# A change to a kernel

A Trainium2 kernel in raw Bass. Each change is traced through the code before it is run; then its result is given, and at the end why.

## The inputs

From the reference program:

~~~python
D_MODEL = 1024
BATCH = 1
SEQ = 256
DEPTH = 1
HEAD_DIM = 64
N_HEADS_DIL = 8
N_HEADS_MOBA = 8
N_HEADS_SELF = N_HEADS_DIL + N_HEADS_MOBA
DIL_WIDTH = N_HEADS_DIL * HEAD_DIM
MOBA_WIDTH = N_HEADS_MOBA * HEAD_DIM
MIX_WIDTH = DIL_WIDTH + MOBA_WIDTH
DILATION_PAIRS = ((128, 1), (512, 4), (2048, 16))
MOBA_BLOCK = 256
MOBA_TOPK = 3
MOBA_QCHUNK = 16
N_BUCKETS = 32
MAX_DISTANCE = 2048
N_MEM = 256
N_HEADS_MEM = 4
HEAD_DIM_MEM = D_MODEL // N_HEADS_MEM
D_FF = 2816
CONV_WIDTH = 3
EPS = 1e-6
NEG_INF = -1e30
DEPTH_2 = 2
GRID_W = 64
CTX_LEN = 256
N_Q_HEADS = 8
N_KV_HEADS = 2
GQA_GROUP = N_Q_HEADS // N_KV_HEADS
HEAD_DIM_2 = 128
ATTN_WIDTH = N_Q_HEADS * HEAD_DIM_2
KV_WIDTH = N_KV_HEADS * HEAD_DIM_2
ROPE_THETA = 10000.0
ROPE_FREQS = HEAD_DIM_2 // 4
Q_BLOCK = 128
ATTN_SCALE = 1.0 / math.sqrt(HEAD_DIM_2)
GMLP_WIDTH = D_MODEL
GMLP_GROUPS = 4
GMLP_GROUP_DIM = GMLP_WIDTH // GMLP_GROUPS
CHUNK = 128
CONV_WIDTH_2 = D_MODEL
CONV_KERNEL = 31
N_BRANCHES = 3
def setup_inputs(seed=0):
    out = dict(first_inputs(seed))
    for name, value in second_inputs(seed + 1).items():
        if name != "x":
            out[name + "_2"] = value
    return out
def setup_inputs(seed=0):
    import zlib
    import numpy as np
    out = dict(_drawn_inputs(seed))
    spreads = {}
    factors = {'g_out_dil': 4.975,
     'g_out_moba': 4.935,
     'g_cross': 8.0,
     'g_mem': 8.0,
     'g_ffn': 4.575,
     'conv_b': 6.783,
     'ctx_2': 2.95,
     'q_norm_g_2': 8.0,
     'k_norm_g_2': 8.0,
     'conv_b_2': 7.782,
     'conv_norm_b_2': 8.0}
    for name, (base, spread) in spreads.items():
        noise = np.random.default_rng([zlib.crc32(name.encode()), seed]).standard_normal(out[name].shape)
        drawn = base * np.exp(spread * noise) if base else spread * noise
        out[name] = __import__('jax').numpy.asarray(drawn.astype(out[name].dtype))
    for name, factor in factors.items():
        out[name] = (out[name] * factor).astype(out[name].dtype)
    return out
~~~

## The kernel

This version passes the check below. Parts that the changes do not touch are left out, as marked.

~~~python
import math
from contextlib import ExitStack
import numpy as np
import concourse.bass as bass
from concourse import mybir
F32 = mybir.dt.float32
F32R = mybir.dt.float32r
I32 = mybir.dt.int32
ALU = mybir.AluOpType
ACT = mybir.ActivationFunctionType
AX = mybir.AxisListType
P = 128
S = 256
D = 1024
KT = D // P
NQ = 4
NW = 512
EPS = 1e-6
# ... lines 19 to 23 left out
NT1 = FF1 // P
# ... lines 25 to 31 left out
LAYERS = 2
class Step:
    def __init__(self, kind, after=None, **args):
        self.kind, self.after = kind, after or {}
        self.of = args.get("of")
        self.l, self.s, self.h, self.g = args.get("l"), args.get("s"), args.get("h"), args.get("g")
        self.c, self.j, self.half = args.get("c"), args.get("j"), args.get("half")
        self.res, self.xn, self.src, self.dst = args.get("res"), args.get("xn"), args.get("src"), args.get("dst")
        self.slot, self.own, self.out = args.get("slot"), args.get("own"), args.get("out")
        self.scale, self.shift, self.imm, self.banks = (args.get(k) for k in ("scale", "shift", "imm", "banks"))
        self.ready, self.wait, self.tab, self.tk = (args.get(k) for k in ("ready", "wait", "tab", "tk"))
        self.rq, self.rk, self.gv, self.gu = (args.get(k) for k in ("rq", "rk", "gv", "gu"))
        self.job, self.taps, self.rb_free = (args.get(k) for k in ("job", "taps", "rb_free"))
        self.tap, self.last = args.get("tap"), args.get("last")
        self.po = args.get("po")
        self.gate, self.first = args.get("gate"), args.get("first")
        self.evac, self.w, self.n0, self.typ = (args.get(k) for k in ("evac", "w", "n0", "typ"))
        self.k0, self.nk, self.cols, self.units, self.aux = (args.get(k) for k in ("k0", "nk", "cols", "units", "aux"))
# ... lines 50 to 71 left out
def make_plan():
    jobs = []
    def job(evac, w, n0, typ, slot, k0=0, nk=KT, n=NW, ready=None, **args):
        units = [[0, 1], [2, 3], [4, 5], [6, 7]] if nk == 8 else [[0, 1], [2, 3], [4], [5]]
        jb = Step("job", evac=evac, w=w, n0=n0, typ=typ, slot=slot, k0=k0, nk=nk, cols=n, units=units,
                             ready=ready or {}, aux=[[], [], [], []], **args)
        jobs.append(jb)
        return jb
    def put(jb, q, kind, **args):
        p = Step(kind, **args)
        jb.aux[q].append(p)
        return p
# ... lines 84 to 87 left out
    def transposed(jb, q, src, slot, ready, scale=None, shift=None, imm=1.0, banks=(0, 1, 2, 3)):
        return put(jb, q, "T", src=src, slot=slot, scale=scale, shift=shift, imm=imm, banks=banks,
                   after={"pe": ready})
    ada = [dict(l=l, c=c) for l in range(LAYERS) for c in range(6 * D // NW)]
    n_ada = [0]
    def ada_job():
# ... lines 94 to 112 stand in the diff
    j_kb = job("cp", "w_in", 2048, "W", 0, ready=u, dst=("RA", 1))
    j_vb = job("cp", "w_in", 2560, "A", 0, ready=u, dst=("Yc", 1))
    a3 = ada_job()
    um = quarters(t_m)
    j_km0 = job("cp", "w_kv", 0, "W", 1, ready=um, dst=("TT", 0))
    j_km1 = job("cp", "w_kv", 512, "W", 1, ready=um, dst=("TT", 1))
    a4 = ada_job()
    j_vm0 = job("cp", "w_kv", 1024, "A", 1, ready=um, dst=("cres", 0))
    j_vm0.after = {"act": [("pn_xn", st_m, 1, 1)]}
    j_vm1 = job("cp", "w_kv", 1536, "A", 1, ready=um, dst=("cres", 1))
    hosts = [j_qb, j_kb, j_vb, a3, j_km0, j_km1, j_vm0, j_vm1]
    srcs = {0: [("cp_done", j_va, 1, 1)], 1: [("cp_done", j_vb, 1, 1)]}
    last = None
    for g in range(8):
        h = hosts[g]
        last = put(h, 0, "ba", g=g, ready=srcs[g // 4])
        put(h, 2, "baT", of=last)
# ... lines 130 to 137 stand in the diff
    y_ready = {0: [("yn_lo", None, 0, 1)], 2: [("yn_lo", None, 0, 2)]}
    j_o0 = job("res", "w_out", 0, "A", 2, ready=y_ready, res="x")
    ada_job()
    j_o1 = job("res", "w_out", 512, "A", 2, res="x")
    def cross_norm(col, jb, wait_job):
        st = put(jb, 0, "pn_stat", res="x", xn="RB",
                 after={"act": [("res_done", wait_job, 1, 1)], "dve": []})
        return transposed(jb, 2, "RB", 0, [("pn_xn", st, 1, 1)], scale=("C1", col))
    t_c = cross_norm(24, ada_job(), j_o1)
    j_q0 = job("cp", "w_q", 0, "W", 0, ready=quarters(t_c), dst=("qT", 0))
    j_q1 = job("cp", "w_q", 512, "W", 0, dst=("qT", 1))
    mh = [ada_job() for _ in range(5)]
    mas = []
    for h in range(HEADS_MEM):
        m = put(mh[h], 0, "ma", h=h, slot=1, ready=[("cp_done", j_q1, 1, 1)])
# ... lines 153 to 155 left out
    j_mo0 = job("res", "w_o", 0, "A", 1, ready={q: [("ma_lo", mas[q], 1, 1)] for q in range(4)}, res="x")
    j_mo1 = job("res", "w_o", 512, "A", 1, res="x")
    put(mh[4], 3, "ctx_load", after={"pool": [("ma_pv", mas[3], 1, 1)]})
    t_f = cross_norm(32, ada_job(), j_mo1)
    def gate_up(c):
        n = min(NW, FF1 - c * NW)
        slot = 1 + (c // 2) % 2
# ... lines 163 to 183 left out
    def prenorm(jb, q, jt, qt, l, s, which, xn, slot, wait=(), po=None):
        st = put(jb, q, "pn_stat", res=s, xn=xn, after={"act": wait, "dve": wait}, po=po)
# ... lines 186 to 190 left out
    def mixer(l, s, t_h, slots, tab=None, kvc=None):
# ... lines 192 to 216 left out
        ba, bg, co = pair(0, "attn", a_), pair(1, "gmlp", b_), pair(2, "conv", b_)
# ... lines 218 to 229 left out
        kv.after = {"act": [("gl_o", gg0, 1, 1)]}
        rk = put(q0, 0, "rk", of=kv, s=s, tab=tab)
        q0.after = {"act": [("rk_done", rk, 1, 1)]}
        tk = put(q1, 2, "tk", of=rk, own=own)
        rq0 = put(q1, 0, "rq", of=q0, s=s, tab=tab)
        q1.after = {"act": [("rq_done", rq0, 1, 1)]}
        tq0 = put(ga1, 0, "tq", of=rq0, banks=(0, 1))
        rq1 = put(gg1, 0, "rq", of=q1, s=s, tab=tab)
        ga1.after = {"act": [("tk_pe", tk, 1, 1)]}
        gg1.after = {"act": [("rq_done", rq1, 1, 1)]}
# ... lines 240 to 261 left out
        ba[0].ready = ba[1].ready = {q: [("at_lo", at[2 * q + 1], 1, 1)] for q in range(NQ)}
# ... lines 263 to 268 left out
        ba[0].after = {"dve": [("sp_done", sp, 1, 1)]}
# ... lines 270 to 295 left out
    def ffn(l, s, host, wait, slot, qs=(0, 1, 2)):
        po = put(host, qs[0], "po", res=s, wait=wait)
# ... lines 298 to 330 left out
    po_c = Step("po", res="c", wait=last_f2)
# ... lines 332 to 337 left out
    kvc = job("kv", "win1", K_OFF, "A", 0, ready=quarters(t_c1), own=0)
    tab = put(f2[6], 0, "tab", l=1, s="x")
    po = put(kvc, 0, "po", res="x", wait=f2[-1])
    t_next = prenorm(kvc, 1, kvc, 3, 1, "x", 0, "RB", 1, po=po)
    J, wo = mixer(1, "x", t_next, (1, 0, 2), tab, kvc)
    f10 = job("relu2", "ff11", 0, "W", 1, c=0, out=0)
    t = ffn(1, "x", f10, wo[1], 1, (0, 0, 0))
    f1, f2 = mlp_jobs(1, "x", t, (1, 0, 2), f10)
    tail = [Step("po", res="x", wait=f2[-1])]
    count = {}
    frees = dict(cp="cp_done", q="q_cp", kv="kv_cp", res="res_done", gelu="ge_out", glu_a="gl_a", glu_g="gl_th",
                 gate="ga_th", branch="br_out", relu2="r2_relu", acc0="ac_cp", acc="ac_add", accy="y_cp", ycp="y_cp",
                 cgate="cg_cp", up="up_mul", ada="ad_cp")
    bank = {}
    def number(x, kind):
        x.n = count.get(kind, 0)
        count[kind] = x.n + 1
    def use(p, banks, after):
        p.bank_free = {b: bank[b] for b in banks if b in bank}
        for b in banks:
# ... lines 358 to 364 stand in the diff
                p.free, gb_count = gb_reader, gb_count + 1
            elif k in ("final", "gv_norm"):
                p.gb = gb_count
                gb_reader = {"final": ("fin_x", None, 0, 1), "gv_norm": ("gn_done", p, 1, 1)}[k]
            elif k == "T":
# ... lines 370 to 372 left out
            elif k == "pp_c":
                use(p, (3,), ("pp_c4", None, 0, 1))
            elif k == "pp":
                use(p, (0,), ("pp_cols", None, 0, 1))
            elif k == "pp2":
                use(p, (0, 1, 2), ("pp_cols2", None, 0, 1))
            elif k == "toep":
                use(p, (3,), ("tp_r", None, 0, 1))
            elif k == "ba":
                use(p, (0, 1), ("ba_sb", p, 2, 2))
            elif k == "baT":
                use(p, (2, 3), ("ba_pt", p.of, 2, 2))
# ... lines 385 to 391 stand in the diff
                use(p, (1,), ("ma_pt", p.of, 1, 1))
            elif k == "maV":
                use(p, (2,), ("ma_lo", p.of, 1, 1))
            elif k == "modT":
                use(p, (3,), ("mf_c", p.of, 1, 1))
# ... lines 397 to 399 left out
            elif k == "tq":
                use(p, p.banks, ("tq_cp", p, 1, 1))
            elif k == "tk":
                use(p, (2,), ("tk_cp", p, 1, 1))
            elif k == "at":
                use(p, (0, 1), ("at_p", p, 2, 2))
            elif k == "atT":
                use(p, (2, 3), ("at_pt", p.of, 1, 1))
            elif k == "atV":
                use(p, (2,), ("at_lo", p.of, 1, 1))
# ... lines 410 to 440 left out
    for i, jb in enumerate(jobs):
        jb.i = i
        jb.two_back = jobs[i - 2] if i >= 2 else None
# ... lines 444 to 459 left out
def build(nc, A, out):
    jobs, tail = make_plan()
    with ExitStack() as ctx:
        def sb(name, shape, dt=F32):
            return ctx.enter_context(nc.sbuf_tensor(name, shape, dt))
        sem = {n: ctx.enter_context(nc.semaphore(n)) for n in SEMS}
# ... lines 466 to 475 left out
        res = {"x": sb("xres", [P, 2 * D]), "c": sb("cres", [P, 2 * D])}
        RA, RB = sb("RA", [P, 2 * D]), sb("RB", [P, 2 * D])
        qT = sb("qT", [P, 8 * S])
        kvb = sb("kvb", [P, 4, 2 * S])
        Pb, PTb = sb("Pb", [P, 2, 2 * S]), sb("PTb", [P, 4 * S])
        AB = sb("AB", [P, 4 * S])
        GLP = sb("GLP", [P, KT, S + 2 * PAD2])
# ... lines 483 to 485 left out
        ident, ones = sb("ident", [P, P]), sb("ones", [P, P])
        C1, C2, CW = sb("C1", [P, P]), sb("C2", [P, 88]), sb("CW", [P, LAYERS, TAPS2 * KT])
# ... lines 488 to 499 left out
        aps = ctx.enter_context(nc.psum_tensor("aps", [P, 4, NW], F32))
# ... lines 501 to 508 left out
        PR = Yc[:, 0:7 * P].rearrange("p (i c) -> p i c", i=7)
# ... lines 510 to 541 left out
            if len(p.banks) == 4:
                return 1
            return 1 if b in (0, 3) else 3
        block = ctx.enter_context(nc.Block())
        @block.sync
# ... lines 547 to 566 stand in the diff
                        sp.wait_ge(lo_done[q], jb.i)
                    sp.dma_start(part(raw, jb, q), weight(jb, q)).then_inc(loaded[q], 16)
            wait(sp, ev("po_x", tail[0], 2, 2))
            sp.dma_start(out[0].rearrange("(m p) d -> p m d", p=P), rows(res["x"])).then_inc(sem["out_st"], 16)
            sp.wait_ge(sem["out_st"], 16)
        @block.gpsimd
        def _(pool):
            def load(dst, src, name):
                pool.dma_start(dst, src).then_inc(sem[name], 16)
            pool.memset(ident[:], 0.0).then_inc(sem["ident_ready"], 1)
            pool.wait_ge(sem["ident_ready"], 1)
            pool.affine_select(out=ident[:], in_=ident[:], compare_op=ALU.not_equal, fill=1.0, base=0,
                               pattern=[[-1, P]], channel_multiplier=1).then_inc(sem["ident_ready"], 1)
            pool.memset(ones[:], 1.0 / D).then_inc(sem["ones_ready"], 1)
            pool.dma_start(tabT[:], A["rel_bias"].rearrange("h b -> b h"),
                           allow_slow_non_contiguous=True).then_inc(sem["rb_in"], 16)
            load(OH, A["onehot"], "rb_in")
            load(MSK, A["mask"], "rb_in")
# ... lines 585 to 595 left out
            def toep(p):
# ... lines 597 to 604 left out
            def ba(p):
# ... lines 606 to 609 left out
            def ctx_load(p):
                wait(pool, *p.after["pool"])
# ... lines 612 to 630 left out
            def gb(p):
                if p.free:
                    wait(pool, p.free)
# ... lines 634 to 646 left out
            def ws_load(p):
# ... lines 648 to 652 left out
                load(tiles(Pb[:, 0, :], 4), A["gmlp_ws"][p.l].rearrange("g p q -> p g q"), "ws_in")
            stages = dict(wsT=ws_load, toep=toep, ba=ba, ctx_load=ctx_load, modfin=modfin, modT=mod_t, gb=gb, tab=tab)
            for jb in jobs:
                for q in range(NQ):
                    for p in jb.aux[q]:
                        if p.kind in stages:
                            stages[p.kind](p)
                if jb.evac == "ada":
                    wait(pool, ev("ad_cp", jb))
                    pool.dma_start(mod_dram.ap()[jb.l, :, jb.n0:jb.n0 + NW], stage[:]).then_inc(sem["ad_st"], 16)
        @block.tensor
        def _(pe):
            mm = nc.tensor.matmul
            def free(p):
                for e in p.bank_free.values():
                    wait(pe, e)
            def pp_c(p):
                pe.wait_ge(sem["ident_ready"], 2)
                pe.wait_ge(sem["c_in"], 32)
# ... lines 672 to 677 stand in the diff
                free(p)
                pe.wait_ge(sem["pr_in2"], 16 * 16)
                nc.tensor.transpose(aps[:, 0, 0:88], PR[0:88, 1, :], ident[0:88, 0:88])
                for i in range(4):
                    t = nc.tensor.transpose(aps[:, 1 + i // 2, 124 * (i % 2):124 * (i % 2) + 124], PR[0:124, 2 + i, :],
                                            ident[0:124, 0:124])
                t.then_inc(sem["pp_pe2"], 1)
            def toep(p):
                free(p)
                pe.wait_ge(sem["rb_in"], 48)
                mm(aps[0:HEADS1, 3, 0:384], tabT[:], OH, start=True, stop=True).then_inc(sem["tp_pe"], 1)
            def T(p):
                wait(pe, *p.after["pe"])
# ... lines 691 to 699 left out
            def ba(p):
                free(p)
                wait(pe, *p.ready)
# ... lines 703 to 709 left out
            def baT(p):
                free(p)
# ... lines 712 to 716 left out
            def baV(p):
                free(p)
                v = tiles(Yc[:, (p.of.g // 4) * 4 * S:(p.of.g // 4 + 1) * 4 * S], 2)
                for hh in range(2):
# ... lines 721 to 723 left out
                    mm(o, v[:, 0, h * HD1:(h + 1) * HD1], PTb[:, hh * 2 * S:hh * 2 * S + S], start=True, stop=False)
                    t = mm(o[:, P:S], v[:, 1, h * HD1:(h + 1) * HD1], PTb[:, hh * 2 * S + S:hh * 2 * S + S + P],
                           start=False, stop=True)
                t.then_inc(sem["ba_pv"], 1)
            def yn_sum(p):
                pe.wait_ge(sem["ones_ready"], 1)
# ... lines 730 to 736 stand in the diff
                wait(pe, *p.ready)
                for m in range(2):
                    for i in range(2):
                        k = 2 * p.h + i
                        t = mm(aps[:, 0, m * S:(m + 1) * S], qT[:, k * S + m * P:k * S + m * P + P],
                               kmT[:, k // 4, (k % 4) * S:(k % 4) * S + S], start=i == 0, stop=i == 1)
                t.then_inc(sem["ma_s"], 1)
            def maT(p):
                free(p)
# ... lines 746 to 751 left out
            def maV(p):
                free(p)
# ... lines 754 to 829 left out
            def diag_mm(p):
                free(p)
                wait(pe, ev("gl_o", p.job), ev("dg_ready", p.of))
# ... lines 833 to 845 left out
            def ln_var(p):
                free(p)
                wait(pe, ev("ln_sq", p.of))
                ln_sum(p, RB, 3).then_inc(sem["ln_vs"], 1)
            stages = dict(pp_c=pp_c, pp=pp, pp2=pp2, toep=toep, T=T, ba=ba, baT=baT, baV=baV, ynM=yn_sum, ma=ma, maT=maT, maV=maV,
                          modT=mod_t, tq=tq, tk=tk, at=at, atT=atT, atV=atV, spatial=spatial, wsT=ws_t,
                          diag_mm=diag_mm, ln_mu=ln_mu, ln_var=ln_var)
            def unit(jb, q):
                pe.wait_ge(lo_done[q], jb.i + 1)
                wait(pe, *jb.ready.get(q, []))
                if q == 0 and jb.two_back:
                    wait(pe, jb.two_back.free)
                o = psum_job(jb)
                ks = jb.units[q]
                for i, k in enumerate(ks):
                    first, last = q == 0 and i == 0, q == NQ - 1 and i == len(ks) - 1
                    if jb.typ == "C":
                        mm(o[:, 0:NW], chi[:, k, :], whi[:, q, i, :], start=first, stop=False)
                        t = mm(o[:, 0:NW], chi[:, k, :], wlo[:, q, i, :], start=False, stop=last)
                    elif jb.typ == "A":
                        for m in range(2):
                            om = o[:, m * NW:(m + 1) * NW]
                            ah, al = ohi[:, jb.slot, k, m * P:(m + 1) * P], olo[:, jb.slot, k, m * P:(m + 1) * P]
                            mm(om, ah, whi[:, q, i, :], start=first, stop=False)
                            mm(om, ah, wlo[:, q, i, :], start=False, stop=False)
                            t = mm(om, al, whi[:, q, i, :], start=False, stop=last)
                    else:
                        for n in range(jb.cols // P):
                            on = o[:, n * S:(n + 1) * S]
                            wh, wl = whi[:, q, i, n * P:(n + 1) * P], wlo[:, q, i, n * P:(n + 1) * P]
                            mm(on, wh, ohi[:, jb.slot, k, :], start=first and n % 2 == 0, stop=False, skip_group_check=True)
# ... lines 877 to 882 stand in the diff
                        if p.kind in stages:
                            stages[p.kind](p)
                    unit(jb, q)
# ... lines 886 to 891 stand in the diff
                ins.then_inc(sem["act_step"], 1)
                act.wait_ge(sem["act_step"], steps[0])
            def squares(src, junk, line, name):
                for m in range(2):
                    A_(junk[:, m, :], src[:, m, :], ACT.Square, accum_out=st[:, line, m:m + 1]).then_inc(sem[name], 1)
            def pn_stat(p):
                wait(act, *p.after["act"])
                x, junk = rows(res[p.res]), rows(flat[p.xn])
                for m in range(2):
                    if p.po:
                        wait(act, ev("po_x", p.po, 2, m + 1))
                    A_(junk[:, m, :], x[:, m, :], ACT.Square, accum_out=st[:, p.n % 2, m:m + 1]).then_inc(sem["pn_ss"], 1)
            def final(p):
                wait(act, *p.after["act"])
                squares(rows(res["x"]), rows(RB), 4, "fin_ss")
            def T(p):
                if p.scale:
                    wait(act, ("pp_cols", None, 0, 1) if p.scale[0] == "C1" else ("mf_c", None, 0, MODS[p.scale[1:3]] + 1))
                for b in p.banks:
                    wait(act, ev("t_pe", p, 4, b + 1))
                    if p.scale:
                        for i in range(2):
                            k = 2 * b + i
                            t = A_(ohi[:, p.slot, k, :], aps[:, b, i * S:(i + 1) * S], ACT.Identity,
                                   scale=column(p.scale, k), bias=column(p.shift, k) if p.shift else 0.0)
# ... lines 917 to 923 stand in the diff
                d0 = 16 + (p.n % 2) * 16
                for hh in range(2):
                    wait(act, ev("ba_nm", p, 2, hh + 1))
                    for m in range(2):
# ... lines 928 to 931 left out
            def baT(p):
# ... lines 933 to 937 left out
            def baV(p):
                wait(act, ev("ba_pv", p.of))
                A_(RB[:, p.of.g * S:(p.of.g + 1) * S], aps[:, 0, 0:S], ACT.Copy).then_inc(sem["ba_y"], 1)
            def yn_squares(p):
                y = RB[:, p.half * 4 * S:(p.half + 1) * 4 * S]
                act.wait_ge(sem["ba_y"], 4 * (p.half + 1))
# ... lines 944 to 947 left out
                A_(AB[:], y, ACT.Square).then_inc(sem["yn_sq"], 1)
            def yn_hi(p):
                y = RB[:, p.half * 4 * S:(p.half + 1) * 4 * S]
                act.wait_ge(sem["yn_y"], p.half + 1)
                A_(ohi[:, p.slot, 4 * p.half:4 * p.half + 4, :], tiles(y, 4), ACT.Copy).then_inc(sem["yn_hi"], 1)
            def ma(p):
# ... lines 954 to 966 left out
            def maV(p):
                wait(act, ev("ma_pv", p.of))
                A_(ohi[:, p.of.slot, 2 * p.of.h:2 * p.of.h + 2, :], tiles(bank(2), 2), ACT.Copy).then_inc(sem["ma_hi"], 1)
# ... lines 970 to 1005 left out
            def atH(p):
                wait(act, ev("at_pv", p.of))
                A_(ohi[:, p.of.slot, p.of.h, :], aps[:, 2, 0:S], ACT.Copy).then_inc(sem["at_hi"], 1)
# ... lines 1009 to 1011 left out
            def conv0(p):
                wait(act, ev("gl_o", p.job))
# ... lines 1014 to 1017 left out
            def diag(p):
# ... lines 1019 to 1021 left out
                for i in range(4):
                    t = A_(Pb[:, p.n % 2, i * P:(i + 1) * P], ident[:], ACT.Copy,
                           scale=CW[:, p.l, p.tap * KT + 4 + i:p.tap * KT + 5 + i])
                t.then_inc(sem["dg_ready"], 1)
            def ln_mu(p):
                wait(act, ev("ln_d", p), p.rb_free)
                A_(RB[:], Yc[:], ACT.Square).then_inc(sem["ln_sq"], 1)
            def ln_out(p):
                wait(act, ev("ln_n", p.of))
                half = slice(p.half * 4 * S, (p.half + 1) * 4 * S)
                for k in range(4 * p.half, 4 * p.half + 4):
                    y = Yc[:, k * S:(k + 1) * S]
                    t = A_(y, y, ACT.Identity, scale=C2[:, 44 * p.l + 16 + k:44 * p.l + 17 + k],
                           bias=C2[:, 44 * p.l + 24 + k:44 * p.l + 25 + k])
                link(t)
                A_(RB[:, half], Yc[:, half], ACT.Tanh, scale=0.5).then_inc(sem["ln_th"], 1)
# ... lines 1038 to 1044 stand in the diff
            def cp(jb, g):
                name, c = jb.dst
                if name == "cres":
                    t = A_(vm[:, :, c * NW:(c + 1) * NW], tiles(g, 2), ACT.Copy)
                elif name == "TT":
# ... lines 1050 to 1053 left out
            def q_rows(jb, g):
                A_(rows(RA)[:, :, jb.c * NW:(jb.c + 1) * NW], tiles(g, 2), ACT.Copy)
                A_(TT[:, 0, :], g, ACT.Square).then_inc(sem["q_cp"], 1)
            def kv_rows(jb, g):
                gt = tiles(g, 2)
                A_(tiles(AB[:, 0:2 * S], 2), gt[:, :, 0:S], ACT.Copy)
                A_(tiles(kvb[:, jb.own + 1, :], 2), gt[:, :, S:2 * S], ACT.Copy)
                A_(tiles(AB[:, 2 * S:4 * S], 2), gt[:, :, 0:S], ACT.Square).then_inc(sem["kv_cp"], 1)
            def gelu(jb, g):
                link(A_(TT[:, 0, :], g, ACT.Square))
                A_(TT[:, 0, :], TT[:, 0, :], ACT.Copy, scale=GELU_A * GELU_B, bias=GELU_A).then_inc(sem["ge_sq"], 1)
# ... lines 1065 to 1067 left out
            def glu_a(jb, g):
                A_(AB[:], g, ACT.Copy).then_inc(sem["gl_a"], 1)
            def glu_g(jb, g):
                A_(TT[:, 1, :], g, ACT.Tanh, scale=0.5).then_inc(sem["gl_th"], 1)
            def gate(jb, g):
                A_(AB[:] if jb.n % 2 == 0 else TT[:, 1, :], g, ACT.Tanh, scale=0.5).then_inc(sem["ga_th"], 1)
# ... lines 1074 to 1083 left out
            def acc0(jb, g):
                A_(rows(RB)[:, :, jb.j * NW:(jb.j + 1) * NW], tiles(g, 2), ACT.Copy).then_inc(sem["ac_cp"], 1)
# ... lines 1086 to 1097 left out
            def cgate(jb, g):
# ... lines 1099 to 1101 left out
                A_(GLP[:, 0:n, PAD2:PAD2 + S], tiles(g[:, 0:n * S], n), ACT.Copy).then_inc(sem["cg_cp"], 1)
            def cgate_tanh(jb, g):
                n = jb.cols // P
                wait(act, ev("cg_v", jb))
                A_(TT[:, 1, 0:n * S], Yc[:, 0:n * S], ACT.Tanh, scale=0.5).then_inc(sem["cg_t"], 1)
            def up(jb, g):
# ... lines 1108 to 1110 left out
                A_(ohi[:, jb.out, k:k + n, :], tiles(TT[:, 0, 0:n * S], n), ACT.Copy, scale=0.5).then_inc(sem["up_hi"], 1)
# ... lines 1112 to 1115 left out
            evacs = dict(cp=cp, q=q_rows, kv=kv_rows, gelu=gelu, glu_a=glu_a, glu_g=glu_g, gate=gate, relu2=relu2, acc0=acc0,
                         ycp=ycp, accy=accy, cgate=cgate, ada=ada)
            second = dict(gelu=gelu_tanh, relu2=relu2_hi, cgate=cgate_tanh, up=up)
            def split(jb, q):
                act.wait_ge(loaded[q], 16 * (jb.i + 1))
# ... lines 1121 to 1128 stand in the diff
                    break
                nxt = jobs[jb.i + 1] if jb.i + 1 < len(jobs) else None
                for q in range(NQ):
                    for p in jb.aux[q]:
                        if p.kind in stages and p.kind not in LATE:
                            stages[p.kind](p)
                    if q == NQ - 1 and jb.evac in evacs:
                        act.wait_ge(used[NQ - 1], jb.i + 1)
                        wait(act, *jb.after.get("act", []))
# ... lines 1138 to 1143 left out
                    for p in jb.aux[q]:
                        if p.kind in LATE:
                            stages[p.kind](p)
        @block.vector
        def _(dve):
            tt, ts, stt = nc.vector.tensor_tensor, nc.vector.tensor_scalar, nc.vector.scalar_tensor_tensor
            steps = [0]
            conv_ops = [0]
            def link(ins):
                steps[0] += 1
                ins.then_inc(sem["dve_step"], 1)
                dve.wait_ge(sem["dve_step"], steps[0])
# ... lines 1156 to 1172 left out
            def pn_stat(p):
                wait(dve, *p.after["dve"])
                if p.po:
                    wait(dve, ev("po_x", p.po, 2, 2))
# ... lines 1177 to 1181 left out
                t.then_inc(sem["pn_xn"], 1)
            def final(p):
                wait(dve, *p.after["dve"])
# ... lines 1185 to 1191 left out
            def po(p):
                wait(dve, p.wait.free)
# ... lines 1194 to 1201 left out
            def T(p):
                if p.scale:
                    wait(dve, ("pp_cols", None, 0, 1) if p.scale[0] == "C1" else ("mf_c", None, 0, MODS[p.scale[1:3]] + 1))
                for b in p.banks:
                    wait(dve, ev("t_hi", p, 4, b + 1))
                    o = olo[:, p.slot, 2 * b:2 * b + 2, :]
                    if p.shift:
                        for i in range(2):
                            k = 2 * b + i
                            t = ts(aps[:, b, i * S:(i + 1) * S], aps[:, b, i * S:(i + 1) * S], column(p.scale, k),
                                   column(p.shift, k), ALU.mult, ALU.add)
                        link(t)
                        t = tt(o, tiles(bank(b), 2), f32(ohi[:, p.slot, 2 * b:2 * b + 2, :]), ALU.subtract)
                    elif p.scale:
                        for i in range(2):
                            k = 2 * b + i
                            t = stt(olo[:, p.slot, k, :], aps[:, b, i * S:(i + 1) * S], column(p.scale, k),
                                    f32(ohi[:, p.slot, k, :]), ALU.mult, ALU.subtract)
# ... lines 1220 to 1226 stand in the diff
                c = csb[:, 1, :].rearrange("p (v k) -> p k v", v=2)
                link(nc.vector.tensor_copy(chi[:, :, 0:2], c))
                tt(chi[:, :, 2:4], c, f32(chi[:, :, 0:2]), ALU.subtract).then_inc(sem["pp_c4"], 1)
            def pp(p):
# ... lines 1231 to 1236 stand in the diff
                    t = ts(CW[:, l, :], aps[:, 1 + l, 0:TAPS2 * KT], 0.5, None, ALU.mult)
                t.then_inc(sem["pp_cols2"], 1)
            def toep(p):
                dve.wait_ge(sem["tp_pe"], 1)
                tt(TR, aps[0:HEADS1, 3, 0:384], MSK, ALU.add).then_inc(sem["tp_r"], 1)
            def ba(p):
# ... lines 1243 to 1258 left out
                for hh in range(2):
                    wait(dve, ev("ba_p", p, 2, hh + 1))
                    e = d0 + 8 + 2 * hh
                    link(nc.vector.reciprocal(den[:, e:e + 2], den[:, e - 4:e - 2]))
                    for m in range(2):
                        x = Pb[:, hh, 0:P] if m == 0 else Pb[:, hh, P:3 * P]
                        t = ts(x, x, den[:, e + m:e + m + 1], None, ALU.mult)
                    t.then_inc(sem["ba_pn"], 1)
            def yn_scale(p):
# ... lines 1268 to 1274 stand in the diff
                    t = stt(y, y, C1[:, 16 + k:17 + k], rs, ALU.mult, ALU.mult)
                t.then_inc(sem["yn_y"], 1)
            def yn_lo(p):
                wait(dve, ("yn_y", None, 0, p.half + 1), ("yn_hi", None, 0, p.half + 1))
                k = slice(4 * p.half, 4 * p.half + 4)
                tt(olo[:, p.slot, k, :], tiles(RB[:, p.half * 4 * S:(p.half + 1) * 4 * S], 4), f32(ohi[:, p.slot, k, :]),
                   ALU.subtract).then_inc(sem["yn_lo"], 1)
            def ma(p):
                d0 = (p.n % 2) * 8
                wait(dve, ev("ma_s", p))
                link(nc.vector.tensor_reduce(den[:, d0:d0 + 2], tiles(bank(0), 2), AX.X, ALU.max, negate=True))
                ts(den[:, d0 + 2:d0 + 4], den[:, d0:d0 + 2], HD_MEM ** -0.5, None, ALU.mult).then_inc(sem["ma_nm"], 1)
                wait(dve, ev("ma_p", p))
                link(nc.vector.reciprocal(den[:, d0 + 6:d0 + 8], den[:, d0 + 4:d0 + 6]))
                for m in range(2):
                    t = ts(Pb[:, m, 0:S], Pb[:, m, 0:S], den[:, d0 + 6 + m:d0 + 7 + m], None, ALU.mult)
# ... lines 1291 to 1310 left out
            def rope(p):
                wait(dve, p.free)
# ... lines 1313 to 1412 left out
            def ln_var(p):
                wait(dve, ev("ln_vs", p))
                x, r, t_ = PTb[:, 0:S], PTb[:, S:2 * S], PTb[:, 2 * S:3 * S]
                link(ts(x, aps[:, 3, 0:S], EPS, None, ALU.add))
# ... lines 1417 to 1419 left out
            def ln_out(p):
                half, ks = slice(p.half * 4 * S, (p.half + 1) * 4 * S), slice(4 * p.half, 4 * p.half + 4)
                wait(dve, ev("ln_th", p))
                stt(RB[:, half], RB[:, half], 1.0, Yc[:, half], ALU.add, ALU.mult).then_inc(sem["ln_r"], 1)
# ... lines 1424 to 1430 stand in the diff
            def res_add(jb, g):
                dve.wait_ge(used[NQ - 1], jb.i + 1)
                x = rows(res[jb.res])[:, :, jb.n0:jb.n0 + NW]
                if jb.n:
# ... lines 1435 to 1440 left out
            def gelu_out(jb, g):
                wait(dve, ev("ge_t", jb))
                stt(rows(flat[jb.dst[0]])[:, :, jb.dst[1] * NW:(jb.dst[1] + 1) * NW], tiles(TT[:, 1, :], 2), 1.0, tiles(g, 2),
                    ALU.add, ALU.mult).then_inc(sem["ge_out"], 1)
            def glu_g(jb, g):
                wait(dve, ev("gl_th", jb), ev("gl_a", jb.of))
                stt(GLP[:, 4 * jb.half:4 * jb.half + 4, PAD2:PAD2 + S], tiles(TT[:, 1, :], 4), 1.0, tiles(AB[:], 4), ALU.add,
# ... lines 1448 to 1506 left out
            def cgate_silu(jb, g):
                n = jb.cols // P
                wait(dve, ev("cg_t", jb), ev("cg_v", jb))
                stt(AB[:, 0:n * S], TT[:, 1, 0:n * S], 1.0, Yc[:, 0:n * S], ALU.add, ALU.mult).then_inc(sem["cg_s"], 1)
            def up(jb, g):
# ... lines 1512 to 1515 left out
                tt(t0, AB[:, 0:n * S], g[:, 0:n * S], ALU.mult).then_inc(sem["up_mul"], 1)
# ... lines 1517 to 1521 left out
                stt(olo[:, jb.out, k:k + n, :], tiles(t0, n), 0.5, f32(ohi[:, jb.out, k:k + n, :]), ALU.mult,
                    ALU.subtract).then_inc(sem["up_lo"], 1)
            evacs = dict(res=res_add, gelu=gelu, branch=branch, relu2=relu2, acc=acc, accy=accy, ycp=ycp, cgate=cgate, up=up)
            second = dict(gelu=gelu_out, relu2=relu2_lo, cgate=cgate_silu, up=up_lo, glu_g=glu_g)
# ... lines 1526 to 1536 stand in the diff
                    po(tail[0])
                    break
                nxt = jobs[jb.i + 1] if jb.i + 1 < len(jobs) else None
                for q in range(NQ):
                    for p in jb.aux[q]:
                        if p.kind in stages and p.kind not in LATE:
                            stages[p.kind](p)
                    if q == NQ - 1 and jb.evac in evacs:
                        wait(dve, *jb.after.get("dve", []))
# ... lines 1546 to 1550 left out
                    for p in jb.aux[q]:
                        if p.kind in LATE:
                            stages[p.kind](p)
FIRST = ["x", "mem", "w_in", "g_mix", "g_out_dil", "g_out_moba", "w_out", "rel_bias", "g_cross", "g_mem", "w_q_mem", "w_kv_mem",
         "w_o_mem", "g_ffn", "w_gate", "w_up", "conv_w", "conv_b", "w_down", "g_final"]
# ... lines 1556 to 1558 left out
def views(t):
    A = {k: t[k] for k in ("rel_bias", "g_final", "onehot", "mask", "cos2", "sinpm")}
    for k in ("x", "mem", "w_in", "g_mix", "g_out_dil", "g_out_moba", "w_out", "g_cross", "g_mem", "g_ffn", "w_gate", "w_up",
              "conv_w", "conv_b", "w_down"):
        A[k] = t[k][0]
# ... lines 1564 to 1567 left out
        A[k] = t[k + "_2"]
# ... lines 1569 to 1585 left out
~~~

## The check

Each version is built for the chip and then run in the instruction-level simulator with its race detector on. The run must end, and the outputs must be finite and agree with the reference within bounds. A version can fail by a data race, a semaphore race, a deadlock, NaN or inf, wrong values, a read of memory that it has not written, or a refusal by the build. The simulator fills memory that was never written with NaN and refuses most reads of bytes that still belong to an earlier tile.

## Change 1, to the kernel above

~~~diff
--- before.py
+++ after.py
@@ -94,19 +94,21 @@
         a = ada[n_ada[0]]
         n_ada[0] += 1
         return job("ada", f"ada{a['l']}", a["c"] * NW, "C", None, l=a["l"], c=a["c"], ready={0: [("pp_c4", None, 0, 1)]})
-    a0 = ada_job()
-    put(a0, 0, "pp_c")
-    st_x = put(a0, 0, "pn_stat", res="x", xn="RB", after={"act": [("x_in", None, 0, 16)], "dve": [("x_in", None, 0, 16)]})
-    put(a0, 2, "pp")
-    t_x = transposed(a0, 3, "RB", 0, [("pn_xn", st_x, 1, 1)], scale=("C1", 0))
+    j_qa = job("cp", "w_in", 0, "W", 0, dst=("qT", 0))
+    st_x = put(j_qa, 0, "pn_stat", res="x", xn="RB", after={"act": [("x_in", None, 0, 16)], "dve": [("x_in", None, 0, 16)]})
+    put(j_qa, 0, "pp")
+    t_x = transposed(j_qa, 0, "RB", 0, [("pn_xn", st_x, 1, 1)], scale=("C1", 0))
     u = quarters(t_x)
-    j_qa = job("cp", "w_in", 0, "W", 0, ready=u, dst=("qT", 0))
-    st_m = put(j_qa, 0, "pn_stat", res="c", xn="RA", after={"act": [("m_in", None, 0, 16)], "dve": [("m_in", None, 0, 16)]})
-    put(j_qa, 1, "toep")
-    t_m = transposed(j_qa, 3, "RA", 1, [("pn_xn", st_m, 1, 1)], scale=("C1", 8))
+    j_qa.ready = u
+    j_qa.first, j_qa.aux[0] = [j_qa.aux[0][:1], [], j_qa.aux[0][1:], []], []
+    put(j_qa, 1, "pp_c")
     j_ka = job("cp", "w_in", 512, "W", 0, ready=u, dst=("qT", 1))
-    put(j_ka, 2, "pp2")
+    st_m = put(j_ka, 0, "pn_stat", res="c", xn="RA", after={"act": [("m_in", None, 0, 16)], "dve": [("m_in", None, 0, 16)]})
+    put(j_ka, 1, "toep")
+    t_m = transposed(j_ka, 3, "RA", 1, [("pn_xn", st_m, 1, 1)], scale=("C1", 8))
+    ada_job()
     j_va = job("cp", "w_in", 1024, "A", 0, ready=u, dst=("Yc", 0))
+    put(j_va, 1, "pp2")
     j_va.after = {"act": [("pp_cols2", None, 0, 1)]}
     j_qb = job("cp", "w_in", 1536, "W", 0, ready=u, dst=("RA", 0))
     j_qb.after = {"act": [("t_pe", t_m, 4, 4)]}
@@ -130,8 +132,8 @@
         put(h, 3, "baV", of=last)
     a5 = ada_job()
     put(j_km1, 1, "ynS", half=0)
-    put(a4, 0, "ynM", half=0)
-    put(j_vm0, 1, "ynL", slot=2, half=0)
+    put(j_vm0, 1, "ynM", half=0)
+    put(j_vm1, 1, "ynL", slot=2, half=0)
     put(a5, 0, "ynS", half=1)
     put(a5, 2, "ynM", half=1)
     put(a5, 3, "ynL", slot=2, half=1)
@@ -358,7 +360,7 @@
             bank[b] = after
     gb_reader, gb_count, conv_ops = None, 0, 0
     for jb in jobs + [None]:
-        for p in ([x for q in jb.aux for x in q] if jb else tail):
+        for p in ([x for q in (jb.first if jb is jobs[0] else []) + jb.aux for x in q] if jb else tail):
             number(p, p.kind)
             k = p.kind
             if k == "gb":
@@ -385,7 +387,7 @@
             elif k == "baV":
                 use(p, (0,), ("ba_y", p.of, 1, 1))
             elif k == "ynM":
-                use(p, (2,), ("yn_y", None, 0, p.half + 1))
+                use(p, (1,), ("yn_y", None, 0, p.half + 1))
             elif k == "ma":
                 use(p, (0,), ("ma_p", p, 1, 1))
             elif k == "maT":
@@ -547,20 +549,11 @@
         def _(sp):
             def load(dst, src, name):
                 sp.dma_start(dst, src).then_inc(sem[name], 16)
-            def small_loads():
-                r = 0
-                for name in ("g_mix", "g_mem", "g_out_dil", "g_out_moba", "g_cross", "g_ffn", "conv_b"):
-                    n = A[name].shape[0] // P
-                    load(PR[r:r + n, 0, :], A[name].rearrange("(k p) -> k p", p=P), "pr_in")
-                    r += n
-                load(PR[r:r + 3 * NT1, 0, :], A["conv_w"].rearrange("t (k p) -> (t k) p", p=P), "pr_in")
             load(PR[0:8, 6, :], A["c"][0].rearrange("(k p) -> k p", p=P), "c_in")
             load(PR[8:16, 6, :], A["c_ctx"].rearrange("(k p) -> k p", p=P), "c_in")
             load(rows(res["x"]), A["x"].rearrange("(m p) d -> p m d", p=P), "x_in")
             for jb in jobs:
                 if jb.i == 1:
-                    small_loads()
-                if jb.i == 2:
                     load(rows(res["c"]), A["mem"].rearrange("(m p) d -> p m d", p=P), "m_in")
                 for q in range(NQ):
                     if jb.i:
@@ -672,6 +665,7 @@
                 nc.tensor.transpose(aps[:, 3, 0:16], PR[0:16, 6, :], ident[0:16, 0:16]).then_inc(sem["pp_pc"], 1)
             def pp(p):
                 free(p)
+                pe.wait_ge(sem["ident_ready"], 2)
                 pe.wait_ge(sem["pr_in"], 16 * 8)
                 nc.tensor.transpose(aps[:, 0, 0:P], PR[:, 0, :], ident[:]).then_inc(sem["pp_pe"], 1)
             def pp2(p):
@@ -730,7 +724,7 @@
                 pe.wait_ge(sem["yn_sq"], p.half + 1)
                 free(p)
                 for k in range(4):
-                    t = mm(aps[:, 2, 0:S], ones[:], AB[:, k * S:(k + 1) * S], start=k == 0, stop=k == 3)
+                    t = mm(aps[:, 1, 0:S], ones[:], AB[:, k * S:(k + 1) * S], start=k == 0, stop=k == 3)
                 t.then_inc(sem["yn_ss"], 1)
             def ma(p):
                 free(p)
@@ -877,6 +871,8 @@
                             mm(on, wh, olo[:, jb.slot, k, :], start=False, stop=False, skip_group_check=True)
                             t = mm(on, wl, ohi[:, jb.slot, k, :], start=False, stop=last, skip_group_check=True)
                 t.then_inc(used[q], 1)
+            for p in jobs[0].first[2]:
+                stages[p.kind](p)
             for jb in jobs:
                 for q in range(NQ):
                     for p in jb.aux[q]:
@@ -886,6 +882,12 @@
         @block.scalar
         def _(act):
             A_ = nc.scalar.activation
+            r = 0
+            for name in ("g_mix", "g_mem", "g_out_dil", "g_out_moba", "g_cross", "g_ffn", "conv_b"):
+                n = A[name].shape[0] // P
+                act.dma_start(PR[r:r + n, 0, :], A[name].rearrange("(k p) -> k p", p=P)).then_inc(sem["pr_in"], 16)
+                r += n
+            act.dma_start(PR[r:r + 3 * NT1, 0, :], A["conv_w"].rearrange("t (k p) -> (t k) p", p=P)).then_inc(sem["pr_in"], 16)
             steps = [0]
             def link(ins):
                 steps[0] += 1
@@ -917,7 +919,7 @@
                     else:
                         t = A_(ohi[:, p.slot, 2 * b:2 * b + 2, :], tiles(bank(b), 2), ACT.Copy, scale=p.imm)
                     t.then_inc(sem["t_hi"], t_step(p, b))
-            def tanh_c():
+            def pp_c(p):
                 act.wait_ge(sem["pp_pc"], 1)
                 A_(csb[:, 0, :], aps[:, 3, 0:16], ACT.Tanh, scale=0.5).then_inc(sem["pp_th"], 1)
             def ba(p):
@@ -1038,7 +1040,7 @@
                 wait(act, ev("ln_r", p))
                 A_(ohi[:, p.slot, 4 * p.half:4 * p.half + 4, :], tiles(RB[:, half], 4), ACT.Copy,
                    scale=0.5).then_inc(sem["ln_hi"], 1)
-            stages = dict(pn_stat=pn_stat, final=final, T=T, ba=ba, baT=baT, baV=baV, ynS=yn_squares, ynL=yn_hi, ma=ma,
+            stages = dict(pn_stat=pn_stat, final=final, T=T, pp_c=pp_c, ba=ba, baT=baT, baV=baV, ynS=yn_squares, ynL=yn_hi, ma=ma,
                           maT=maT, maV=maV, wsT=wsT_, tq=tq, tk=tk, atE=atE, atS=atS, atT=atT, atH=atH, gv_sq=gv_sq,
                           conv0=conv0, diag=diag, ln_mu=ln_mu, ln_out=ln_out)
             LATE = ("conv0", "diag")
@@ -1121,8 +1123,10 @@
                 if jb.i:
                     act.wait_ge(used[q], jb.i)
                 A_(part(whi, jb, q), part(raw, jb, q), ACT.Copy).then_inc(hi_done[q], 1)
-            tanh_c()
             for q in range(NQ):
+                for p in jobs[0].first[q]:
+                    if p.kind in stages:
+                        stages[p.kind](p)
                 split(jobs[0], q)
             for jb in jobs + [None]:
                 if jb is None:
@@ -1220,7 +1224,7 @@
                     else:
                         t = stt(o, tiles(bank(b), 2), p.imm, f32(ohi[:, p.slot, 2 * b:2 * b + 2, :]), ALU.mult, ALU.subtract)
                     t.then_inc(sem["t_lo"], t_step(p, b))
-            def silu_c():
+            def pp_c(p):
                 dve.wait_ge(sem["pp_th"], 1)
                 link(stt(csb[:, 1, :], csb[:, 0, :], 1.0, aps[:, 3, 0:16], ALU.add, ALU.mult))
                 link(ts(csb[:, 1, :], csb[:, 1, :], 0.5, None, ALU.mult))
@@ -1231,6 +1235,7 @@
                 dve.wait_ge(sem["pp_pe"], 1)
                 nc.vector.tensor_copy(C1[:], aps[:, 0, 0:P]).then_inc(sem["pp_cols"], 1)
             def pp2(p):
+                link(nc.vector.memset(GLP[:, :, :].rearrange("p a b -> p (a b)"), 0.0))
                 dve.wait_ge(sem["pp_pe2"], 1)
                 nc.vector.tensor_copy(C2[:], aps[:, 0, 0:88])
                 for l in range(LAYERS):
@@ -1268,7 +1273,7 @@
                 rs, x, t_ = GB[:, 0:S], GB[:, S:2 * S], GB[:, 2 * S:3 * S]
                 dve.wait_ge(sem["yn_ss"], p.half + 1)
                 dve.wait_ge(sem["tp_st"], 16)
-                link(ts(x, aps[:, 2, 0:S], 2.0, EPS, ALU.mult, ALU.add))
+                link(ts(x, aps[:, 1, 0:S], 2.0, EPS, ALU.mult, ALU.add))
                 rsqrt(rs, x, t_)
                 for k in range(4 * p.half, 4 * p.half + 4):
                     y = RB[:, k * S:(k + 1) * S]
@@ -1424,7 +1429,7 @@
                 wait(dve, ev("ln_hi", p))
                 stt(olo[:, p.slot, ks, :], tiles(RB[:, half], 4), 0.5, f32(ohi[:, p.slot, ks, :]), ALU.mult,
                     ALU.subtract).then_inc(sem["ln_lo"], 1)
-            stages = dict(pn_stat=pn_stat, final=final, po=po, T=T, pp=pp, pp2=pp2, toep=toep, ba=ba, ynM=yn_scale, ynL=yn_lo, ma=ma,
+            stages = dict(pn_stat=pn_stat, final=final, po=po, T=T, pp_c=pp_c, pp=pp, pp2=pp2, toep=toep, ba=ba, ynM=yn_scale, ynL=yn_lo, ma=ma,
                           maV=maV, modfin=modfin, modT=mod_t, rope=rope, rq=rq, rk=rk, at=at, atR=atR, atL=atL, gv_norm=gv_norm, spatial=spatial,
                           conv=conv, diag_add=diag_add, ln_mu=ln_mu, ln_var=ln_var, ln_out=ln_out)
             LATE = ("conv", "ynM", "diag_add", "rq", "rk", "gv_norm", "final")
@@ -1526,11 +1531,11 @@
             def split(jb, q):
                 dve.wait_ge(hi_done[q], jb.i + 1)
                 tt(part(wlo, jb, q), part(raw, jb, q), f32(part(whi, jb, q)), ALU.subtract).then_inc(lo_done[q], 1)
-            link(nc.vector.memset(GLP[:, :, :].rearrange("p a b -> p (a b)"), 0.0))
             link(nc.vector.memset(MF[:, :, :].rearrange("p a b -> p (a b)"), 1.0))
             link(nc.vector.memset(chi[:, :, :].rearrange("p a b -> p (a b)").bitcast(F32), 0.0))
-            silu_c()
             for q in range(NQ):
+                for p in jobs[0].first[q]:
+                    stages[p.kind](p)
                 split(jobs[0], q)
             for jb in jobs + [None]:
                 if jb is None:
~~~

### Trace

1. Hunks in order.
 - Plan: job 0 becomes `j_qa` (was an ada job). It gets `first = [[pn_stat], [], [pp, T], []]`, and `pp_c` sits in quarter 1. `pn_stat` of c, `toep` and `t_m` go to `j_ka`; an ada job follows as job 2; `pp2` goes to `j_va` quarter 1.
 - `ynM` half 0 goes from `a4` to `j_vm0` quarter 1, and `ynL` half 0 to `j_vm1` quarter 1.
 - Numbering loop: `first` goes before `aux` for job 0. `ynM` claims PSUM bank 1 instead of 2.
 - SP: `small_loads` is removed; the `mem` load moves to job 1. ACT issues the eight `pr_in` loads.
 - PE: `pp` waits on `ident_ready`; `ynM` writes bank 1; `first[2]` runs before the job loop.
 - ACT and DVE: `tanh_c` and `silu_c` become stage `pp_c`; `first[q]` runs before each `split(jobs[0], q)`. DVE's `GLP` memset moves into `pp2`; `yn_scale` reads bank 1.

2. Do the eight loads match the wait? Rows are 8+8+4+4+8+8+22+66 = 128, so `PR[:, 0, :]` is full. Eight increments of 16 give 128, the value in `pe.wait_ge(sem["pr_in"], 16 * 8)`. Waiting on the full total is sound although the DMAs finish in any order: the Trainium skill says on its DMA page that only the full count shows landed data. The issue from ACT is a plain copy, which that engine may issue. `c_in` uses `PR[..., 6, :]`, disjoint bytes.

3. Names and stages. DVE's prologue runs `stages[p.kind](p)` with no filter: `pn_stat`, `pp` and `T` are all in its dict. ACT filters, and skips `pp`. PE runs `first[2]`, `pp` then `T`, both in its dict. `pn_stat` in `first[0]` has no PE part. Pool has no stage for any of these three, so its loop over `aux` loses nothing. `pp_c` was added to the ACT and DVE dicts and was already in PE's.

4. Prologue by hand, looking for a cycle.
 - ACT: issues loads; `pn_stat` waits `x_in` 16, raises `pn_ss`; `split(0,0)` and `split(0,1)` wait `loaded`; then `T` waits `pp_cols`.
 - DVE: two memsets; `pn_stat` reaches `pn_xn`; `split` 0 and 1 wait `hi_done`, which ACT raised before its `T`; then `pp` waits `pp_pe`.
 - PE: `pp` waits `ident_ready` 2 and `pr_in` 128, both from producers that wait for nothing here; then `T` waits `pn_xn` and the bank 0 event `pp_cols`.
 - DVE raises `pp_cols`; ACT `T` takes each bank at `t_pe` and raises `t_hi`; DVE follows with `t_lo`. Splits 2 and 3 follow on both engines. No engine waits on something that its own later work must supply.
 SP's job 0 weight loads have no wait (`if jb.i`), so `loaded` is always reached.

5. Main loop, job 0. PE `unit(j_qa, 0)` needs `lo_done[0]` 1 and the T events in `u`; both come from the prologue. Quarter 1: PE `pp_c`. Bank 3 was claimed by `T` in the numbering order `pn_stat, pp, T, pp_c`, matching PE's own order, so `free(p)` covers the last `T` access. ACT at quarter 0 prepares job 1 after `used[0]`, which PE raises before `pp_c`; then ACT `pp_c` waits `pp_pc`, DVE `pp_c` waits `pp_th`. Straight chain.

6. Does the ada job still have `chi`? Its `ready` is `pp_c4`, raised by DVE in job 0 quarter 1; the ada job is now job 2. The zero memset of `chi` is linked before it. The number of ada jobs is unchanged (one removed at the head, one added after `j_ka`), so `ada[n_ada[0]]` stays in range.

7. Job 1. SP loads `mem` at `jb.i == 1` with no wait on compute; ACT and DVE wait `m_in` 16. PE `toep` takes bank 3 after `pp_c4`; DVE `toep` raises `tp_r`. `t_m` at quarter 3 takes banks 0 to 3, bank 3 after `tp_r`. `j_qb` overwrites `RA` only after `("t_pe", t_m, 4, 4)`. The relative planning order `toep`, `t_m`, `pp2` is the old one.

8. `pp2` in job 3, and `PR` inside `Yc`. The `j_va` evacuation writes `Yc`, over `PR`. Its `after` holds ACT for `pp_cols2`, which DVE raises in quarter 1 after PE's `pp_pe2`; the evacuation is in quarter 3. All `PR` reads (`pp`, `pp_c`, `pp2`) precede `pp_pe2` on PE, whose matmuls the Trainium skill's tensor engine page says complete in order. `pp2`'s banks 0 to 2 follow `t_m`; `ba` for g=0, in `j_qb`, then waits `pp_cols2` on its banks.

9. The late `GLP` memset: could something use `GLP` earlier? Printed users are `cgate`, `glu_g` and the convs, far later. The memset is linked and precedes `pp_cols2` on DVE, and ACT waits for that in `j_va`, so later ACT writes into `GLP` are ordered. Where the `ba` bias tile lands is in left-out lines; a tile inside `GLP` would have spoilt the zero pads. Undecided by the printed text, with no sign against.

10. `ynM` half 0 in bank 1. Host `j_vm0` runs `ba`(6) at quarter 0, `ynM` at 1, `baT` at 2, `baV` at 3.
 - `ynM` waits `ba_sb` of g=6 through `bank_free`; `baT` uses 2 and 3, `baV` uses 0.
 - `ba`(7) in `j_vm1` quarter 0 claims bank 1 and waits `yn_y` 1.
 - DVE's `yn_scale` is in `LATE`: after the split for `j_vm1` quarter 1, which needs `used[1]` of `j_vm0`, raised by PE before `ba`(7). No cycle.
 - The write `aps[:, 1, 0:S]` and the read `ts(x, aps[:, 1, 0:S], ...)` changed together with `use(p, (1,), ...)`.

11. `ynL` half 0 in `j_vm1` quarter 1 waits `yn_y` 1, raised a job earlier. DVE `yn_lo` waits `yn_hi`. `j_o0` waits `yn_lo` 1 and 2; 1 is reached in `j_vm1`, 2 still in `a5`. The middle case: half 1 in `a5` has `ba`(7) and `yn_y` 1 behind it, then takes bank 1; `maT` later waits `yn_y` 2.

12. `AB` now lives longer: squares at `j_km1` quarter 1, read at `j_vm0` quarter 1, with the `a4` evacuation in between. That evacuation writes `stage`, whose declaration is left out; `cp` evacuations go to `TT` and `cres`. Half 1's squares come in `a5`, after `ynM` half 0 on PE; the guard sits in left-out lines 944 to 947. `RB` groups 0 to 3 are not rewritten by `baV` of g 6 or 7.

13. Weighing. The riskiest new access is `ynM` in bank 1 between `ba`(6) and `ba`(7); `use(p, (1,), ("yn_y", None, 0, p.half + 1))` closes it on both sides. What remains is unseen aliasing: `stage` against `AB`, and the bias tile against `GLP`. Nothing printed shows a fault, so the forecast is a pass, with a race or wrong values through such an alias as the next likeliest outcome.

Verdict before the run: it passes the check (chance of passing: 80 in 100).

### Result

The version failed with a data race.

~~~text
PsumBankConflict: PSUM bank conflict (core 0): PE WRITE(aps) and the earlier Activation READ(aps) both use PSUM bank 7, partitions 0-31, and nothing orders them: the earlier instruction is Activation instruction #20 and engine PE is only synchronized with Activation instructions through #14.
Prior Instruction I-15064 : ACT Activation out=[dt.float32r@ohi_set+1792:[[6144, 128], [1, 256]]] in=[dt.float32@aps_set+1792:[[2048, 128], [1, 256]], 0, dt.float32@C1_set+7:[[128, 128], [1, 1]], 0] func=ActivationFunctionType.Identity  update:S[t_hi]++1
Current Instruction I-1725 :  PE Matmult wait:S[c_in]>=32 out=[dt.float32@aps_set+1536:[[2048, 128], [1, 16]]] in=[dt.float32@ident_set:[[128, 16], [1, 16]], dt.float32@Yc_set+768:[[2048, 16], [1, 128]]] start_tensor_calc=True stop_tensor_calc=True is_transpose=True tile_size=(32, 128) tile_position=(0, 0)  update:S[pp_pc]++1
~~~

## Trying a fix

The message pairs an ACT read in `T`, `aps_set+1792` with scale `C1_set+7` (bank 3, k = 7), with PE's `pp_c` transpose into `aps_set+1536`, also bank 3 of `aps`; the report calls it PSUM bank 7. PE is synchronized only through ACT instruction 14; the read is 20.

Step 5 says `free(p)` covers this, but PE's `pp_c` never calls it: its waits are `ident_ready` and `c_in`. The plan does compute `p.bank_free` through `use(p, (3,), ...)`. Formerly `pp_c` was the first stage in bank 3. The line `put(j_qa, 1, "pp_c")` now puts it after the prologue's `T`, and `unit(j_qa, 0)` need not wait for the later banks.

The repair must make PE wait for bank 3's release. Calling `free(p)` there keeps the new order; the neighbouring `pp`, `pp2` and `toep` already call it.

~~~diff
--- before.py
+++ after.py
@@ -661,4 +661,5 @@
                     wait(pe, e)
             def pp_c(p):
+                free(p)
                 pe.wait_ge(sem["ident_ready"], 2)
                 pe.wait_ge(sem["c_in"], 32)
~~~

`T` precedes `pp_c` in the numbering, so `bank_free` holds the release of bank 3 by `T`. ACT and DVE finish that `T` in their prologues, before anything that needs `pp_pc`, so the added wait closes no cycle. It adds no increment, count or space. The remaining risk is a second fault that this one hid: the late `GLP` memset or the longer life of `AB` may meet an alias in left-out lines. A pass is likelier. Chance of passing: 82 in 100.

The patched version passed the check.

The pass confirms that the added `free(p)` orders the bank 3 write, and that no second fault, such as the `GLP` memset or the life of `AB`, stops the check. It cures the fault and gives up no part of the change. What `T` records as its release of bank 3, and whether PE's `T` calls `free(p)` as `pp`, `pp2` and `toep` do, stand in left-out lines; the patched version was not run on a chip.

## Why change 1 failed

`use(p, (3,), ("pp_c4", None, 0, 1))` only makes records: the bank's previous release in `bank_free`, and `pp_c4` as the release for the next user; for `pp_c` the wait exists where `free(p)` turns the first record into `wait(pe, e)`. In the passing kernel `put(a0, 0, "pp_c")` stood first, so bank 3 had no earlier user and `pp_c` needed no such wait.

A chip is exposed to harm: the Trainium skill's PSUM page says overlapping accesses by two engines to one bank and quadrant raise `PSUM_COLLISION` and can return wrong data.

The trace in hindsight. Step 5 went wrong. It says "`free(p)` covers the last `T` access", but the printed body of PE's `pp_c` has no such call. The step checked that the numbering order gives `pp_c` the right claim on bank 3, and assumed that the stage waits on it. The neighbouring `pp`, `toep`, `ba`, `ma` and `ln_var` all open with `free(p)`, so the gap is visible in the code.

Step 5 also noted that `unit(j_qa, 0)` needs the T events, without asking which. Quarter 0 of that job consumes k = 0 and 1, which `T` makes from bank 0. The contents of `quarters` are left out, but the report shows PE ordered only through ACT instruction 14, short of the bank 3 read at 20, so that wait did not cover it.

The 128 rows of step 2 and the move of `ynM` to bank 1 in step 10 hold. Step 11 has a smaller slip in "`maT` later waits `yn_y` 2": the transposes of `t_c`, with `banks=(0, 1, 2, 3)`, stand between, so `t_c` takes bank 1 after `yn_y` 2 and `maT` follows a later user. Step 13 ranked `ynM` as the riskiest access, when `pp_c` was, and its "Nothing printed shows a fault" is false.

To carry over. When a change moves a stage behind another user of its PSUM bank, check that the writing engine is ordered after that use, by a wait in the stage's own body or by an earlier wait that covers it; a planner entry such as `use(...)` orders nothing until some code, here `free(p)`, waits on it.
